# A change to a kernel

A Trainium2 kernel in Tile. Each change is traced through the code before it is run; then its result is given, and at the end why.

## The inputs

From the reference program:

~~~python
D_MODEL = 2048
BATCH = 1
SEQ = 256
DEPTH = 2
DEC_BATCH = 1
DEC_SEQ = 64
PAST_LEN = 256
CHUNK = 64
N_EVEN = (DEPTH + 1) // 2
N_ODD = DEPTH // 2
EPS = 1e-6
SSM_HEAD_DIM = 64
SSM_INNER = D_MODEL
SSM_HEADS = SSM_INNER // SSM_HEAD_DIM
SSM_GROUPS = 4
SSM_STATE = 128
SSM_CONV = 4
SSM_CONV_DIM = SSM_INNER + 2 * SSM_GROUPS * SSM_STATE
ATT_HEAD_DIM = 64
ATT_INNER = D_MODEL
ATT_HEADS = ATT_INNER // ATT_HEAD_DIM
ATT_KV_HEADS = 8
ATT_GROUP = ATT_HEADS // ATT_KV_HEADS
KV_DIM = ATT_KV_HEADS * ATT_HEAD_DIM
WINDOW = 128
CONV_WIDTH = 2 * D_MODEL
SHORT_CONV = 3
EVEN_PROJ = 2 * SSM_INNER + 2 * SSM_GROUPS * SSM_STATE + SSM_HEADS + 2 * ATT_INNER + 2 * KV_DIM
EVEN_MIX = SSM_INNER + ATT_INNER
kernel_name = "hybrid_ssd_swa_shortconv_stream_step"
_drawn_inputs = setup_inputs
def setup_inputs(seed: int = 0) -> dict:
    key = jax.random.key(seed)
    ks = jax.random.split(key, 32)
    def nrm(k, shape, s=1.0):
        return s * jax.random.normal(k, shape, jnp.float32)
    D = D_MODEL
    dt0 = jnp.exp(jax.random.uniform(ks[13], (N_EVEN, SSM_HEADS), jnp.float32, math.log(1e-3), math.log(1e-1)))
    return {
        'x_prompt': nrm(ks[0], (BATCH, SEQ, D)),
        'x_sample': nrm(ks[1], (DEC_BATCH, DEC_SEQ, D)),
        'c_prompt': nrm(ks[2], (BATCH, D)),
        'c_sample': nrm(ks[3], (DEC_BATCH, D)),
        'cache_k': nrm(ks[4], (N_EVEN, DEC_BATCH, WINDOW, ATT_KV_HEADS, ATT_HEAD_DIM)),
        'cache_v': nrm(ks[5], (N_EVEN, DEC_BATCH, WINDOW, ATT_KV_HEADS, ATT_HEAD_DIM)),
        'state_conv_a': nrm(ks[6], (N_EVEN, DEC_BATCH, SSM_CONV - 1, SSM_CONV_DIM)),
        'state_ssm': nrm(ks[7], (N_EVEN, DEC_BATCH, SSM_HEADS, SSM_HEAD_DIM, SSM_STATE), 0.1),
        'state_conv_c': nrm(ks[8], (N_ODD, DEC_BATCH, SHORT_CONV - 1, CONV_WIDTH)),
        'w_ada': nrm(ks[9], (DEPTH, D, 3 * D), D ** -0.5),
        'b_ada': nrm(ks[10], (DEPTH, 3 * D), 0.01),
        'norm_pre': 1.0 + nrm(ks[11], (DEPTH, D), 0.1),
        'norm_post': 1.0 + nrm(ks[12], (DEPTH, D), 0.1),
        'w_in_even': nrm(ks[14], (N_EVEN, D, EVEN_PROJ), D ** -0.5),
        'conv_a_w': nrm(ks[15], (N_EVEN, SSM_CONV, SSM_CONV_DIM), SSM_CONV ** -0.5),
        'conv_a_b': nrm(ks[16], (N_EVEN, SSM_CONV_DIM), 0.1),
        'dt_bias': dt0 + jnp.log(-jnp.expm1(-dt0)),
        'a_log': jnp.log(jax.random.uniform(ks[17], (N_EVEN, SSM_HEADS), jnp.float32, 1.0, 16.0)),
        'd_skip': 1.0 + nrm(ks[18], (N_EVEN, SSM_HEADS), 0.1),
        'norm_ssm': 1.0 + nrm(ks[19], (N_EVEN, SSM_INNER), 0.1),
        'sinks': nrm(ks[20], (N_EVEN, ATT_HEADS)),
        'w_out_even': nrm(ks[21], (N_EVEN, EVEN_MIX, D), EVEN_MIX ** -0.5),
        'w_in_odd': nrm(ks[22], (N_ODD, D, 4 * CONV_WIDTH), D ** -0.5),
        'conv_c_w': nrm(ks[23], (N_ODD, SHORT_CONV, CONV_WIDTH), SHORT_CONV ** -0.5),
        'w_out_odd': nrm(ks[24], (N_ODD, CONV_WIDTH, D), CONV_WIDTH ** -0.5),
    }
def setup_inputs(seed=0):
    import zlib
    import numpy as np
    out = dict(_drawn_inputs(seed))
    spreads = {}
    factors = {'sinks': 8.0}
    for name, (base, spread) in spreads.items():
        noise = np.random.default_rng([zlib.crc32(name.encode()), seed]).standard_normal(out[name].shape)
        drawn = base * np.exp(spread * noise) if base else spread * noise
        out[name] = __import__('jax').numpy.asarray(drawn.astype(out[name].dtype))
    for name, factor in factors.items():
        out[name] = (out[name] * factor).astype(out[name].dtype)
    return out
~~~

## The kernel

This version passes the check below.

~~~python
from contextlib import ExitStack
import concourse.bass as bass
import concourse.tile as tile
from concourse import mybir
from concourse.masks import make_identity
from concourse._compat import with_exitstack
F32 = mybir.dt.float32
F32R = mybir.dt.float32r
I32 = mybir.dt.int32
AF = mybir.ActivationFunctionType
ALU = mybir.AluOpType
AX = mybir.AxisListType
PSUM = bass.MemoryType.PSUM
D = 2048
KT = D // 128
TP, TS = 256, 64
T = TP + TS
NH = 32
NEG = -1.0e30
EPS = 1e-6
LOOK = 2
SPE = 18
AHEAD = 3
RATE_A, RATE_B, RATE_C, RATE_D = 0.55, 0.2, 0.6, 0.14
SEGS = ((0, 0, TP), (1, TP, T))
@with_exitstack
def hybrid_stream_step(ctx: ExitStack, tc: tile.TileContext, i, o):
    nc = tc.nc
    V, S, G, PE = nc.vector, nc.scalar, nc.gpsimd, nc.tensor
    const = ctx.enter_context(tc.tile_pool(name="const", bufs=1))
    wp = ctx.enter_context(tc.tile_pool(name="wp", bufs=3))
    act = ctx.enter_context(tc.tile_pool(name="act", bufs=21))
    psm = ctx.enter_context(tc.tile_pool(name="psm", bufs=3, space=PSUM))
    pss = ctx.enter_context(tc.tile_pool(name="pss", bufs=4, space=PSUM))
    psa = ctx.enter_context(tc.tile_pool(name="psa", bufs=1, space=PSUM))
    dram = ctx.enter_context(tc.tile_pool(name="dram", bufs=1, space=bass.MemoryType.DRAM))
    wk = ctx.enter_context(tc.tile_pool(name="wk", bufs=2))
    ev = ExitStack()
    sp = [ev.enter_context(tc.tile_pool(name="spe", bufs=SPE)), 512]
    def gtile(name, dt=F32):
        return act.tile([128, 4, T], dt, tag="G", name=name)
    def stile(shape, name):
        t = sp[0].tile([128, sp[1]], F32, tag="S", name=name)
        n = 1
        for d in shape[1:]:
            n *= d
        t = t[:, 0:n]
        if len(shape) == 3:
            t = t.rearrange("p (a b) -> p a b", a=shape[1])
        return t[0 : shape[0]]
    def mmps(name):
        return psm.tile([128, T], F32, tag="mm", name=name)
    def sps(shape, name):
        return pss.tile(shape, F32, tag="sm", name=name)
    def load(name, ap, pool=None, eng=None):
        t = (pool or const).tile(list(ap.shape), F32, name=name)
        (eng or nc.sync).dma_start(t, ap)
        return t
    cT = load("cT", i["cT"])
    xin = [gtile(f"x{g}") for g in range(4)]
    for g in range(4):
        nc.sync.dma_start(xin[g], i["xT"][:, 4 * g : 4 * g + 4, :])
    w0 = [act.tile([128, 4, 256], F32, tag="G", name=f"w0_{n}") for n in range(8)]
    for n in range(4):
        nc.sync.dma_start(w0[n], i["wada0"][n])
    early = [wp.tile([128, 16, 128], F32, tag="w", name=f"early{n}") for n in range(2)]
    for n in range(2):
        nc.sync.dma_start(early[n][:, 0:8, :], i["ws1"][0][n])
    for n in range(4, 8):
        nc.sync.dma_start(w0[n], i["wada0"][n])
    bada = load("bada", i["badaT"], eng=G)
    gpre = load("gpre", i["gpreT"], eng=G)
    gpost = load("gpost", i["gpostT"], eng=G)
    V.tensor_scalar(bada[:, :, 1, :], bada[:, :, 1, :], 1.0, None, op0=ALU.add)
    ident = const.tile([128, 128], F32, name="ident")
    make_identity(nc, ident)
    ones = const.tile([128, 128], F32, name="ones")
    V.memset(ones, 1.0)
    tri = const.tile([128, 128], F32, name="tri")
    G.affine_select(tri, ones, pattern=[[1, 128]], base=0, channel_multiplier=-1, compare_op=ALU.is_ge, fill=0.0)
    cs = const.tile([128, KT, 32], F32, name="cs")
    V.memset(cs, 0.0)
    S.activation(cs[:, :, 0:2], cT, AF.Silu)
    es = const.tile([128, 2, 32], F32, name="es")
    V.memset(es, 0.0)
    for s in range(2):
        V.memset(es[:, s, s : s + 1], 1.0)
    jobs, tasks, wait = [], [], [0]
    side = {"gen": None, "rate": 0.0, "due": 0.0}
    def tick():
        if side["gen"]:
            side["due"] += side["rate"]
            while side["due"] >= 1.0:
                side["due"] -= 1.0
                if next(side["gen"], None) is None:
                    side["gen"] = None
                    break
        if tasks:
            wait[0] -= 1
            if wait[0] <= 0:
                step()
    def step():
        w = next(tasks[0], None)
        if w is None:
            tasks.pop(0)
            w = 1
        wait[0] = w
    def run():
        for _ in jobs.pop(0)():
            tick()
    def flush():
        while jobs:
            run()
    def finish_tasks():
        while tasks:
            step()
    def finish_side():
        while side["gen"] and next(side["gen"], None) is not None:
            pass
        side["gen"] = None
    def split(dst_h, dst_l, src):
        S.activation(dst_h, src, AF.Copy)
        V.tensor_tensor(dst_l, src, dst_h.bitcast(F32), op=ALU.subtract)
    def block(src, name, entries, h):
        if early:
            w = early.pop(0)
        else:
            w = wp.tile([128, 16, 128], F32, tag="w", name=name)
            nc.sync.dma_start(w[:, 0 : len(entries), :], src)
        for hf in range(len(entries) // 8):
            wh = wp.tile([128, 8, 128], F32R, tag="wh", name=f"{name}h{hf}")
            wl = wp.tile([128, 8, 128], F32R, tag="wl", name=f"{name}l{hf}")
            split(wh, wl, w[:, 8 * hf : 8 * hf + 8, :])
            def mm(wh=wh, wl=wl, part=entries[8 * hf : 8 * hf + 8]):
                for n, (get, kt, st, en, then) in enumerate(part):
                    ps = get()
                    xh, xl = h[0][kt // 4][:, kt % 4, :], h[1][kt // 4][:, kt % 4, :]
                    PE.matmul(ps, lhsT=wh[:, n, :], rhs=xh, start=st, stop=False)
                    PE.matmul(ps, lhsT=wh[:, n, :], rhs=xl, start=False, stop=False)
                    PE.matmul(ps, lhsT=wl[:, n, :], rhs=xh, start=False, stop=en)
                    if then:
                        then(ps)
                    if n % 4 == 3:
                        yield
            jobs.append(mm)
            while len(jobs) > LOOK:
                run()
    def once(name, make=mmps):
        got = []
        def get():
            if not got:
                got.append(make(name))
            return got[0]
        return get
    def unit(src, name, h, then):
        get = once("p" + name)
        block(src, "w" + name, [(get, k, k == 0, k == 15, then if k == 15 else None) for k in range(16)], h)
    def pair(src, name, h, k0, then):
        en = []
        for n in range(2):
            get = once(f"p{name}{n}")
            en += [(get, k0 + k, k == 0, k == 7, then[n] if k == 7 else None) for k in range(8)]
        block(src, "w" + name, en, h)
    mod = [const.tile([128, 3, KT, 2], F32, name=f"mod{l}") for l in range(2)]
    ada_ps = {}
    def ada_pe(l, b, sub, make=None, end=True, raw=None):
        if sub == 0:
            ada_ps[b] = make(f"adap{b}")[:, 0:128] if make else psa.tile([128, 128], F32, tag="ada", name=f"adap{l}_{b}")
        ps = ada_ps[b]
        w = raw
        if raw is None:
            w = wp.tile([128, 4, 512], F32, tag="w", name=f"adaw{l}_{b}_{sub}")
            nc.sync.dma_start(w, i["wada"][l, b, sub])
        for k in range(4):
            kt = 4 * sub + k
            for q in range(4):
                PE.matmul(ps[32 * q : 32 * q + 32, :], lhsT=cs[:, kt, :],
                          rhs=(w[k] if raw else w[:, k, :])[:, 128 * q : 128 * q + 128],
                          start=kt == 0, stop=kt == 15)
        if sub == 3 and end:
            ada_end(l, b, ps)
    def ada_side(blocks):
        kts = [(l, b, kt) for l, b in blocks for kt in range(16)]
        raw = {}
        def fetch(n):
            if n < len(kts):
                l, b, kt = kts[n]
                raw[n] = stile([128, 512], f"adas{l}_{b}_{kt}")
                nc.sync.dma_start(raw[n], i["wada"][l, b, kt // 4, :, kt % 4, :])
        for n in range(AHEAD):
            fetch(n)
        yield 1
        acc = None
        for n, (l, b, kt) in enumerate(kts):
            fetch(n + AHEAD)
            w = raw.pop(n)
            if kt == 0:
                acc = [stile([128, 512], f"adac{l}_{b}_{s}") for s in range(2)]
            for s in range(2):
                c = cs[:, kt, s : s + 1]
                if kt == 0:
                    V.tensor_scalar(acc[s], w, c, None, op0=ALU.mult)
                else:
                    V.scalar_tensor_tensor(acc[s], w, c, acc[s], op0=ALU.mult, op1=ALU.add)
            if kt == 15:
                ps = psa.tile([128, 128], F32, tag="ada", name=f"adap{l}_{b}")
                for s in range(2):
                    for q in range(4):
                        PE.matmul(ps[32 * q : 32 * q + 32, :], lhsT=es[:, s, :],
                                  rhs=acc[s][:, 128 * q : 128 * q + 128], start=s == 0, stop=s == 1)
                ada_end(l, b, ps)
            yield 1
    def ada_end(l, b, ps, one=None):
        row = wk.tile([128, 128], F32, tag="arow", name=f"adar{l}_{b}_{one}")
        nr = 128 if one is None else 64
        S.activation(row[0:nr], ps[0:nr], AF.Copy)
        pt = sps([128, 128], f"adat{l}_{b}_{one}")
        PE.transpose(pt[:, 0:nr], row[0:nr], ident[0:nr, 0:nr])
        got = pt.rearrange("p (q s) -> p q s", q=4)[:, :, 0:2]
        if one is not None:
            for m in range(2):
                V.tensor_scalar(mod[0][:, m, one, :], got[:, m, :], bada[:, 0, m, one : one + 1],
                                gpre[:, 0, one : one + 1] if m else 1.0, op0=ALU.add, op1=ALU.mult)
        elif b < 8:
            dst = mod[l][:, 0:2, 2 * b : 2 * b + 2, :]
            bia = bada[:, l, 0:2, 2 * b : 2 * b + 2]
            V.tensor_tensor(dst, got.rearrange("p (m t) s -> p m t s", m=2),
                            bia.unsqueeze(3).to_broadcast([128, 2, 2, 2]), op=ALU.add)
            V.tensor_tensor(dst[:, 1], dst[:, 1],
                            gpre[:, l, 2 * b : 2 * b + 2].unsqueeze(2).to_broadcast([128, 2, 2]),
                            op=ALU.mult)
        else:
            t0 = 4 * (b - 8)
            dst = mod[l][:, 2, t0 : t0 + 4, :]
            V.tensor_tensor(dst, got, bada[:, l, 2, t0 : t0 + 4].unsqueeze(2).to_broadcast([128, 4, 2]),
                            op=ALU.add)
            V.tensor_tensor(dst, dst, gpost[:, l, t0 : t0 + 4].unsqueeze(2).to_broadcast([128, 4, 2]),
                            op=ALU.mult)
    TB = ((0, 0, 128), (128, 0, 128), (192, 64, 64))
    def rstd(ps, n, name, table=False):
        v = wk.tile([128, 3], F32, tag="rv", name=name + "v")
        vh = wk.tile([128, 3], F32, tag="rh", name=name + "h")
        y = wk.tile([128, 3], F32, tag="ry", name=name + "y")
        t = wk.tile([128, 3], F32, tag="rt", name=name + "t")
        V.tensor_scalar(v, ps, 1.0 / n, EPS, op0=ALU.mult, op1=ALU.add)
        V.tensor_scalar(vh, ps, -0.5 / n, -0.5 * EPS, op0=ALU.mult, op1=ALU.add)
        if table:
            S.activation(t, v, AF.Sqrt)
            V.reciprocal(y, t)
        else:
            V.tensor_scalar(t.bitcast(I32), v.bitcast(I32), 1, None, op0=ALU.logical_shift_right)
            V.tensor_scalar(y.bitcast(I32), t.bitcast(I32), -1.0, float(0x5F3759DF), op0=ALU.mult, op1=ALU.add)
        for _ in range(1 if table else 3):
            V.tensor_tensor(t, y, y, op=ALU.mult)
            V.tensor_tensor(t, t, vh, op=ALU.mult)
            V.scalar_tensor_tensor(y, t, 1.5, y, op0=ALU.add, op1=ALU.mult)
        dg = wk.tile([128, 3, 128], F32, tag="dg", name=name + "d", bufs=1)
        pb = sps([128, T], name + "b")
        for b, (t0, c0, n_) in enumerate(TB):
            V.tensor_scalar(dg[:, b, :], ident, y[:, b : b + 1], None, op0=ALU.mult)
            PE.matmul(pb[:, t0 + c0 : t0 + c0 + n_], lhsT=ones, rhs=dg[:, b, c0 : c0 + n_], start=True, stop=True)
        return pb
    def by_token(acc, name, one):
        ps = sps([128, 3], name)
        for b, (t0, _, _) in enumerate(TB):
            PE.matmul(ps[:, b : b + 1], lhsT=acc[:, t0 : t0 + 128], rhs=one, start=True, stop=True)
        return ps
    def sumsq(acc, t, first, name):
        sq = stile([128, T], name)
        S.activation(sq, t, AF.Square)
        if first:
            V.tensor_copy(acc, sq)
        else:
            V.tensor_tensor(acc, acc, sq, op=ALU.add)
    def modulate(xt, rs, l, k0, nk, h):
        for kt in range(k0, k0 + nk):
            g, k = kt // 4, kt % 4
            if k == 0:
                h[0].append(gtile(f"hh{l}_{g}", F32R))
                h[1].append(gtile(f"hl{l}_{g}", F32R))
            t = stile([128, T], f"mt{l}_{kt}")
            for s, a, b in SEGS:
                sc, sh = mod[l][:, 1, kt, s : s + 1], mod[l][:, 0, kt, s : s + 1]
                hi = h[0][g][:, k, a:b]
                V.scalar_tensor_tensor(t[:, a:b], xt[g][:, k, a:b], sc, rs[:, a:b], op0=ALU.mult, op1=ALU.mult)
                S.activation(hi, t[:, a:b], AF.Identity, bias=sh)
                V.scalar_tensor_tensor(h[1][g][:, k, a:b], t[:, a:b], sh, hi.bitcast(F32),
                                       op0=ALU.add, op1=ALU.subtract)
    first = [(0, b, sub) for b in range(8) for sub in range(4)]
    sums = [stile([128, T], f"ss{n}") for n in range(2)]
    for k in range(KT):
        sumsq(sums[k % 2], xin[k // 4][:, k % 4, :], k < 2, f"ss0_{k}")
    acc0 = sums[0]
    V.tensor_tensor(acc0, acc0, sums[1], op=ALU.add)
    rsb = stile([128, T], "rsb")
    S.activation(rsb, rstd(by_token(acc0, "ss0t", ones[:, 0:1]), D, "r0"), AF.Copy)
    del first[0:4]
    del first[-4:]
    def ada_first(t):
        ps = psa.tile([128, 128], F32, tag="ada", name=f"adaf{t}")
        for kt in range(16):
            for q in range(2):
                PE.matmul(ps[32 * q : 32 * q + 32, :], lhsT=cs[:, kt, :],
                          rhs=w0[4 * t + kt // 4][:, kt % 4, 128 * q : 128 * q + 128], start=kt == 0, stop=kt == 15)
        ada_end(0, 0, ps, t)
    ada_first(0)
    ep = ev.enter_context(tc.tile_pool(name="ep", bufs=1))
    kT = [stile([128, 448], f"kT{p}") for p in range(4)]
    vt = [stile([128 if n < 3 else 64, 512], f"vt{n}") for n in range(4)]
    for p in range(4):
        G.dma_start(kT[p][:, 256:384], i["cachekT"][:, p, :])
    G.dma_start(vt[2], i["cachev"])
    sinks = load("sinks", i["sinksT"], ep, G)
    cw = load("cw", i["convaw"], ep, G)
    cb = load("cb", i["convab"], ep, G)
    dskip = load("dskip", i["dskipT"], ep, G)
    nssm = load("nssm", i["normssm"], ep, G)
    dtb = load("dtb", i["dtb"], ep, G)
    cprev = load("cprev", i["cprev"], ep, G)
    alog = ep.tile([128, NH], F32, name="alog")
    G.dma_start(alog, i["alog"].to_broadcast([128, NH]))
    nca = ep.tile([128, 24, 2, 3], F32, name="nca")
    h0 = ([], [])
    acc = [gtile(f"acc{g}") for g in range(2)]
    qps = {p: act.tile([128, 5, 4, 64], F32, tag="G", name=f"q{p}") for p in range(2)}
    gps = {p: gtile(f"g{p}") for p in range(2)}
    PIECES = ((0, 1), (1, 1), (2, 2), (4, 4), (8, 4), (12, 4))
    def start_unit(n, ps, j):
        g, u = n // 4, n % 4
        if g < 2:
            a = dst = acc[g][:, u, :]
        elif g % 2 == 0:
            a = dst = qps[g // 2 - 1][:, :, u, :]
            ps = ps.rearrange("p (c t) -> p c t", c=5)
        else:
            a = dst = gps[g // 2 - 1][:, u, :]
        if j == 0:
            S.activation(a, ps, AF.Copy)
            return
        end = j == len(PIECES) - 1
        if end and g == 0:
            for s0, s1, d0 in ((0, 256, 0), (256, 320, 384)):
                V.tensor_tensor(kT[u][:, d0 : d0 + s1 - s0], ps[:, s0:s1], a[:, s0:s1], op=ALU.add)
            G.dma_start(o["nk"][:, u, 0, :], kT[u][:, 128:256])
            G.dma_start(o["nk"][:, u, 1, :], kT[u][:, 320:448])
            return
        if end and g == 1:
            dst = stile([128, T], f"vT{u}")
        V.tensor_tensor(dst, ps, a, op=ALU.add)
        if end and g == 1:
            for m, t0, nt in ((0, 0, 128), (1, 128, 128), (3, 256, 64)):
                pt = sps([128, 128], f"vp{u}_{m}")
                PE.transpose(pt[0:nt, :], dst[:, t0 : t0 + nt], ident)
                S.activation(vt[m][:, 128 * u : 128 * u + 128], pt[0:nt, :], AF.Copy)
    modulate(xin, rsb, 0, 0, 1, h0)
    for j, (k0, nk) in enumerate(PIECES):
        nxt = PIECES[j + 1] if j + 1 < len(PIECES) else None
        left = [2 * nxt[1] if nxt and j else 0]
        aside = j == len(PIECES) - 2
        if aside:
            left[0] -= 4
        if j == 1:
            side["gen"], side["rate"] = ada_side([(0, b) for b in range(7, 8)]), 0.24
        total = left[0]
        def then(n, ps, j=j, left=left, total=total, nxt=nxt):
            start_unit(n, ps, j)
            if j == 0 and n == 8:
                ada_first(1)
                modulate(xin, rsb, 0, 1, 1, h0)
            while left[0] and (total - left[0]) < total * (n + 1) / 19:
                ada_pe(*first.pop(0))
                left[0] -= 1
                if not left[0] and not aside:
                    modulate(xin, rsb, 0, *nxt, h0)
            if aside and n == 17:
                finish_side()
                modulate(xin, rsb, 0, *nxt, h0)
        src = i["ws1"][k0] if nk == 1 else i["ws2"] if nk == 2 else i["ws4"][k0 // 4 - 1]
        nu = 8 if nk == 1 else 16 // nk
        for g in range(24 // nu):
            en = []
            for u in range(nu):
                n = nu * g + u
                get = once(f"s{j}_{n}")
                en += [(get, k0 + k, k == 0, k == nk - 1,
                        (lambda ps, n=n, f=then: f(n, ps)) if k == nk - 1 else None) for k in range(nk)]
            block(src[g], f"ws{j}{g}", en, h0)
    side["gen"] = ada_side([(0, b) for b in range(8, 12)] + [(1, b) for b in range(5)])
    later = [(1, b, sub) for b in range(5, 8) for sub in range(4)]
    side["rate"] = RATE_A
    CH = (
        (0, 0, 64, 0, ((0, 64),)),
        (64, 0, 128, 0, ((0, 128),)),
        (128, 0, 192, 0, ((0, 128), (1, 64))),
        (192, 64, 192, 64, ((0, 128), (1, 128))),
        (256, 256, 192, 0, ((2, 128), (3, 64))),
    )
    yah, yal = [None] * 4, [None] * 4
    def attention(p):
        qp, gp = qps.pop(p), gps.pop(p)
        S.activation(gp, gp, AF.Silu)
        ya = gtile(f"ya{p}")
        sk = sinks[:, p, :]
        prs = {}
        def scores(c):
            q0, k0, nk, c0, vb = CH[c]
            nm = f"{p}_{c}"
            ss = [sps([128, 2, 256], f"s{nm}{h}") for h in range(2)]
            for u in range(2):
                for h in range(2):
                    PE.matmul(ss[h][:, u, 0:nk], lhsT=qp[64 * h : 64 * h + 64, c, 2 * u : 2 * u + 2, :],
                              rhs=kT[p][64 * h : 64 * h + 64, k0 : k0 + nk], start=True, stop=True)
            mx = wk.tile([128, 4], F32, tag="mx", bufs=4, name=f"mx{nm}")
            for h in range(2):
                V.tensor_reduce(mx[:, 2 * h : 2 * h + 2], ss[h][:, :, 0:nk], axis=AX.X, op=ALU.max)
            V.scalar_tensor_tensor(mx, mx, 0.125, sk, op0=ALU.mult, op1=ALU.max)
            V.tensor_scalar(mx, mx, -1.0, None, op0=ALU.mult)
            pe = wk.tile([128, 4], F32, tag="es", bufs=4, name=f"es{nm}")
            V.tensor_tensor(pe, sk, mx, op=ALU.add)
            pr = [stile([128, 2, 256], f"pr{nm}{h}") for h in range(2)]
            sm = wk.tile([128, 4], F32, tag="sum", bufs=4, name=f"sum{nm}")
            for u in range(4):
                S.activation(pr[u // 2][:, u % 2, c0 : c0 + nk], ss[u // 2][:, u % 2, 0:nk], AF.Exp,
                             bias=mx[:, u : u + 1], scale=0.125, accum_out=sm[:, u : u + 1])
            S.activation(pe, pe, AF.Exp)
            if c0:
                for h in range(2):
                    G.memset(pr[h][:, :, 0:c0], 0.0)
            V.tensor_tensor(sm, sm, pe, op=ALU.add)
            V.reciprocal(sm, sm)
            for h in range(2):
                V.tensor_tensor(pr[h][:, :, c0 : c0 + nk], pr[h][:, :, c0 : c0 + nk],
                                sm[:, 2 * h : 2 * h + 2].unsqueeze(2).to_broadcast([128, 2, nk]), op=ALU.mult)
            prs[c] = pr
        def turn(c):
            pr = prs.pop(c)
            pts = []
            for n, (_, kk) in enumerate(CH[c][4]):
                pp = sps([128, 4, 128], f"pt{p}_{c}{n}")
                for u in range(4):
                    PE.transpose(pp[0:kk, u, :], pr[u // 2][:, u % 2, 128 * n : 128 * n + kk], ident)
                pt = stile([128, 4, 128], f"pts{p}_{c}{n}")
                (S.activation(pt[0:kk], pp[0:kk], AF.Copy) if n == 0 else V.tensor_copy(pt[0:kk], pp[0:kk]))
                pts.append(pt)
            prs[c] = pts
        def values(c):
            pts, q0, vb = prs.pop(c), CH[c][0], CH[c][4]
            po = sps([128, 4, 64], f"o{p}_{c}")
            for n, (b, kk) in enumerate(vb):
                for h in range(2):
                    d0 = 128 * p + 64 * h
                    PE.matmul(po[64 * h : 64 * h + 64], lhsT=vt[b][0:kk, d0 : d0 + 64],
                              rhs=pts[n][0:kk, 2 * h : 2 * h + 2, :], start=n == 0, stop=n == len(vb) - 1)
            V.tensor_tensor(ya[:, :, q0 : q0 + 64], po, gp[:, :, q0 : q0 + 64], op=ALU.mult)
        for n in range(7):
            if n < 5:
                scores(n)
            yield 1
            if n >= 2:
                values(n - 2)
            yield 1
            if 1 <= n < 6:
                turn(n - 1)
            yield 1
        yah[p], yal[p] = gtile(f"yah{p}", F32R), gtile(f"yal{p}", F32R)
        split(yah[p], yal[p], ya)
    wie = i["wie"]
    flush()
    G.dma_start(o["nv"][0], vt[1])
    G.dma_start(o["nv"][1, 0:64], vt[2][64:128, :])
    G.dma_start(o["nv"][1, 64:128], vt[3])
    tasks += [attention(0), attention(1)]
    for p in range(2, 4):
        qps[p] = act.tile([128, 5, 4, 64], F32, tag="G", name=f"q{p}")
        gps[p] = gtile(f"g{p}")
        for r in range(8):
            def then(ps, p=p, r=r):
                if r < 4:
                    S.activation(qps[p][:, :, r, :], ps.rearrange("p (c t) -> p c t", c=5), AF.Copy)
                else:
                    S.activation(gps[p][:, r - 4, :], ps, AF.Copy)
                if r == 7:
                    tasks.append(attention(p))
            unit(wie[8 * p - 16 + r], f"q{p}{r}", h0, then)
    BL = ((0, 128), (128, 128), (256, 64))
    acs_b = dram.tile([3, NH, 128], F32, name="acs_b")
    acs_t = dram.tile([NH, T], F32, name="acs_t")
    dt = ep.tile([128, 3, NH], F32, name="dt")
    acum = ep.tile([128, 3, NH], F32, name="acum")
    te = ep.tile([128, 3, NH], F32, name="te")
    dec = ep.tile([128, 3, NH], F32, name="dec")
    def steps(ps):
        dtr = stile([32, T], "dtr")
        V.tensor_scalar(dtr, ps[0:32, :], dtb[:, 0:1], None, op0=ALU.add)
        tasks.append(time_steps(dtr))
    def time_steps(dtr):
        yield 1
        pd = sps([128, 3, NH], "dtp")
        V.memset(dt, 0.0)
        for b, (t0, nt) in enumerate(BL):
            PE.transpose(pd[0:nt, b, :], dtr[:, t0 : t0 + nt], ident[0:32, 0:32])
            V.tensor_copy(dt[0:nt, b, :], pd[0:nt, b, :])
        yield 1
        e_ = stile([128, 3, NH], "spe")
        s_ = stile([128, 3, NH], "sps")
        q_ = stile([128, 3, NH], "spq")
        S.activation(e_, dt, AF.Abs)
        S.activation(e_, e_, AF.Exp, scale=-1.0)
        V.tensor_scalar(s_, e_, 2.0, None, op0=ALU.add)
        V.reciprocal(s_, s_)
        V.tensor_tensor(s_, s_, e_, op=ALU.mult)
        V.tensor_tensor(q_, s_, s_, op=ALU.mult)
        V.tensor_scalar(e_, q_, 2.0 / 17, 2.0 / 15, op0=ALU.mult, op1=ALU.add)
        for n in (13, 11, 9, 7, 5, 3, 1):
            V.tensor_tensor(e_, e_, q_, op=ALU.mult)
            V.tensor_scalar(e_, e_, 2.0 / n, None, op0=ALU.add)
        V.tensor_tensor(e_, e_, s_, op=ALU.mult)
        V.scalar_tensor_tensor(dt, dt, 0.0, e_, op0=ALU.max, op1=ALU.add)
        ealog = stile([128, NH], "ealog")
        S.activation(ealog, alog, AF.Exp)
        dta = stile([128, 3, NH], "dta")
        V.scalar_tensor_tensor(dta, dt, -1.0, ealog.unsqueeze(1).to_broadcast([128, 3, NH]),
                               op0=ALU.mult, op1=ALU.mult)
        V.memset(dta[64:128, 2, :], 0.0)
        yield 5
        acp = sps([128, 2, 3, NH], "acp")
        PE.matmul(acp[:, 0], lhsT=tri, rhs=dta, start=True, stop=True)
        PE.matmul(acp[:, 1], lhsT=ones, rhs=dta, start=True, stop=True)
        V.tensor_copy(acum, acp[:, 0])
        V.tensor_tensor(te, acp[:, 1], acum, op=ALU.subtract)
        S.activation(te, te, AF.Exp)
        S.activation(dec, acp[:, 1], AF.Exp)
        V.tensor_scalar(acum, acum, -1.0, None, op0=ALU.mult)
        atp = sps([32, T], "atp")
        for b, (t0, nt) in enumerate(BL):
            PE.matmul(atp[:, t0 : t0 + nt], lhsT=dta[0:nt, b, :], rhs=tri[0:nt, 0:nt], start=True, stop=True)
        at = stile([32, T], "acumT")
        V.tensor_copy(at, atp)
        G.dma_start(acs_t, at)
        for b, (t0, nt) in enumerate(BL):
            G.dma_start(acs_b[b, :, 0:nt], at[:, t0 : t0 + nt])
    unit(wie[16], "dt", h0, steps)
    bTs, cTs, xss, zs = {}, {}, {}, {}
    def conv(ci, dst):
        def then(ps):
            xp = stile([128, 326], f"xp{ci}")
            G.memset(xp[:, 0:3], 0.0)
            G.tensor_copy(xp[:, 259:262], cprev[:, ci, :])
            S.activation(xp[:, 3:259], ps[:, 0:256], AF.Copy)
            S.activation(xp[:, 262:326], ps[:, 256:320], AF.Copy)
            G.tensor_copy(nca[:, ci, 0, :], xp[:, 256:259])
            G.tensor_copy(nca[:, ci, 1, :], xp[:, 323:326])
            cv = stile([128, 323], f"cv{ci}")
            S.activation(cv, xp[:, 0:323], AF.Identity, scale=cw[:, ci, 0:1], bias=cb[:, ci : ci + 1])
            for n in range(1, 3):
                V.scalar_tensor_tensor(cv, xp[:, n : n + 323], cw[:, ci, n : n + 1], cv, op0=ALU.mult, op1=ALU.add)
            for d0, c0, n in ((0, 0, 256), (256, 259, 64)):
                V.scalar_tensor_tensor(dst[:, d0 : d0 + n], xp[:, c0 + 3 : c0 + 3 + n], cw[:, ci, 3:4],
                                       cv[:, c0 : c0 + n], op0=ALU.mult, op1=ALU.add)
        return then
    ysh, ysl = [None] * 4, [None] * 4
    def ssd(g):
        bT, cT_, xs, z = bTs.pop(g), cTs.pop(g), xss.pop(g), zs.pop(g)
        hs = slice(8 * g, 8 * g + 8)
        sgs, xds, xws, bts, hst = {}, {}, {}, {}, [None]
        y = gtile(f"y{g}")
        def fetch(b):
            t0, nt = BL[b]
            sgs[b] = [stile([128, 4, 128], f"sg{g}_{b}{n}")[0:nt, :, 0:nt] for n in range(2)]
            for n in range(2):
                sg = sgs[b][n]
                h0_ = 8 * g + 4 * n
                G.dma_start(sg, acs_b[b : b + 1, h0_ : h0_ + 4, 0:nt].to_broadcast([nt, 4, nt]))
                G.affine_select(sg, sg, pattern=[[0, 4], [1, nt]], base=0, channel_multiplier=-1,
                                compare_op=ALU.is_ge, fill=NEG)
        def decay(b):
            nt = BL[b][1]
            for n in range(2):
                for h in range(4):
                    hd = 8 * g + 4 * n + h
                    S.activation(sgs[b][n][:, h, :], sgs[b][n][:, h, :], AF.Exp, bias=acum[0:nt, b, hd : hd + 1])
        def inputs(b):
            t0, nt = BL[b]
            nm = f"{g}_{b}"
            bc = [nt, 8, 64]
            px = sps([128, 8, 64], "px" + nm)
            for n in range(4):
                PE.transpose(px[0:nt, 2 * n : 2 * n + 2, :], xs[:, n, t0 : t0 + nt], ident)
            xds[b] = stile([128, 8, 64], "xd" + nm)[0:nt]
            V.tensor_tensor(xds[b], px[0:nt], dt[0:nt, b, hs].unsqueeze(2).to_broadcast(bc), op=ALU.mult)
            xws[b] = stile([128, 8, 64], "xw" + nm)[0:nt]
            V.tensor_tensor(xws[b], xds[b], te[0:nt, b, hs].unsqueeze(2).to_broadcast(bc), op=ALU.mult)
            pb = sps([128, 128], "pb" + nm)
            PE.transpose(pb[0:nt], bT[:, t0 : t0 + nt], ident)
            bts[b] = wk.tile([128, 128], F32, tag="bt", name="bt" + nm)
            S.activation(bts[b][0:nt], pb[0:nt], AF.Copy)
        def mix(b):
            t0, nt = BL[b]
            pcb = sps([128, 128], f"cb{g}_{b}")
            PE.matmul(pcb[0:nt, 0:nt], lhsT=bT[:, t0 : t0 + nt], rhs=cT_[:, t0 : t0 + nt], start=True, stop=True)
            for sg in sgs[b]:
                V.tensor_tensor(sg, sg, pcb[0:nt, 0:nt].unsqueeze(1).to_broadcast([nt, 4, nt]), op=ALU.mult)
        def outputs(b):
            t0, nt = BL[b]
            xd, sg = xds.pop(b), sgs.pop(b)
            yc = y[:, :, t0 : t0 + nt]
            if b == 2:
                hst[0] = stile([128, 8, 64], f"hs{g}")
                G.dma_start(hst[0], i["ssmT"][:, hs, :])
            if b:
                po = sps([128, 4, 128], f"yo{g}_{b}")[:, :, 0:nt]
                for n in range(4):
                    PE.matmul(po[:, n, :], lhsT=hst[0][:, 2 * n : 2 * n + 2, :], rhs=cT_[:, t0 : t0 + nt],
                              start=True, stop=True)
                for n in range(2):
                    V.tensor_tensor(yc[:, 2 * n : 2 * n + 2], po[:, 2 * n : 2 * n + 2],
                                    ea[n][:, :, t0 - 128 : t0 - 128 + nt], op=ALU.mult)
            pd = sps([128, 4, 128], f"yd{g}_{b}")[:, :, 0:nt]
            for h in range(8):
                PE.matmul(pd[64 * (h % 2) : 64 * (h % 2) + 64, h // 2, :], lhsT=xd[:, h, :],
                          rhs=sg[h // 4][:, h % 4, :], start=True, stop=True)
            if b:
                V.tensor_tensor(yc, yc, pd, op=ALU.add)
            else:
                S.activation(yc, pd, AF.Copy)
        def states(b):
            nt = BL[b][1]
            pst = sps([128, 8, 64], f"st{g}_{b}")
            PE.matmul(pst, lhsT=bts.pop(b)[0:nt, :], rhs=xws.pop(b), start=True, stop=True)
            hn = stile([128, 8, 64], f"h{g}_{b}")
            if b:
                V.tensor_tensor(hn, hst[0], dec[:, b, hs].unsqueeze(2).to_broadcast([128, 8, 64]), op=ALU.mult)
                V.tensor_tensor(hn, hn, pst, op=ALU.add)
                G.dma_start(o["nssm"][:, b - 1, hs, :], hn)
            else:
                S.activation(hn, pst, AF.Copy)
            hst[0] = hn
        fetch(0)
        ea = [stile([128, 2, 192], f"ea{g}{n}") for n in range(2)]
        av = acs_t.rearrange("(c two) t -> two c t", two=2)
        for n in range(2):
            for h in range(2):
                G.dma_start(ea[n][64 * h : 64 * h + 64],
                            av[h : h + 1, 4 * g + 2 * n : 4 * g + 2 * n + 2, 128:T].to_broadcast([64, 2, 192]))
        S.activation(bT, bT, AF.Silu)
        S.activation(cT_, cT_, AF.Silu)
        S.activation(xs, xs, AF.Silu)
        S.activation(z, z, AF.Silu)
        inputs(0)
        yield 2
        fetch(1)
        yield 3
        decay(0)
        yield 1
        for n in range(2):
            S.activation(ea[n], ea[n], AF.Exp)
        mix(0)
        yield 1
        states(0)
        yield 1
        inputs(1)
        yield 1
        decay(1)
        outputs(0)
        yield 2
        fetch(2)
        mix(1)
        yield 2
        outputs(1)
        yield 1
        states(1)
        yield 1
        inputs(2)
        yield 1
        decay(2)
        yield 1
        mix(2)
        yield 2
        outputs(2)
        yield 1
        states(2)
        yield 1
        acc = stile([128, T], f"sa{g}")
        for n in range(4):
            V.scalar_tensor_tensor(y[:, n, :], xs[:, n, :], dskip[:, 4 * g + n : 4 * g + n + 1], y[:, n, :],
                                   op0=ALU.mult, op1=ALU.add)
            V.tensor_tensor(y[:, n, :], y[:, n, :], z[:, n, :], op=ALU.mult)
            sumsq(acc, y[:, n, :], n == 0, f"sa{g}{n}")
            yield 1
        yield 4
        rs = rstd(by_token(acc, f"sat{g}", ones[:, 0:1]), 512, f"rg{g}")
        yield 2
        ysh[g], ysl[g] = gtile(f"ysh{g}", F32R), gtile(f"ysl{g}", F32R)
        for n in range(4):
            V.scalar_tensor_tensor(y[:, n, :], y[:, n, :], nssm[:, 4 * g + n : 4 * g + n + 1], rs,
                                   op0=ALU.mult, op1=ALU.mult)
            split(ysh[g][:, n, :], ysl[g][:, n, :], y[:, n, :])
            if n == 1:
                yield 1
    woe = i["woe"]
    ot = [None] * 4
    def group_z(g):
        zs[g] = gtile(f"z{g}")
        for n in range(4):
            unit(wie[17 + 10 * g + n], f"z{g}{n}", h0,
                 lambda ps, g=g, n=n: S.activation(zs[g][:, n, :], ps, AF.Copy))
    def group_xbc(g):
        bTs[g], cTs[g], xss[g] = stile([128, T], f"bT{g}"), stile([128, T], f"cT{g}"), gtile(f"xs{g}")
        for n in range(6):
            f = conv(16 + g, bTs[g]) if n == 0 else conv(20 + g, cTs[g]) if n == 1 else conv(4 * g + n - 2, xss[g][:, n - 2, :])
            def then(ps, f=f, n=n):
                f(ps)
                if n == 5:
                    tasks.append(ssd(g))
            unit(wie[21 + 10 * g + n], f"x{g}{n}", h0, then)
    group_z(0)
    ya = (yah, yal)
    for n in range(KT):
        def then(ps, n=n):
            if n % 4 == 0:
                ot[n // 4] = gtile(f"o{n // 4}")
            S.activation(ot[n // 4][:, n % 4, :], ps, AF.Copy)
        if n == 0:
            jobs.append(lambda: iter(finish_tasks() or ()))
        unit(woe[n], f"oa{n}", ya, then)
    side["rate"] = RATE_B
    group_xbc(0)
    for g in range(1, 4):
        group_z(g)
        group_xbc(g)
    facc = wk.tile([128, T], F32, tag="facc", name="facc0", bufs=1)
    def close(n, l, ps):
        t = ot[n // 4][:, n % 4, :]
        V.tensor_tensor(t, ps, t, op=ALU.add)
        sumsq(facc, t, n == 0, f"fq{l}{n}")
        if n == KT - 3:
            S.activation(wk.tile([128, 1], F32, tag="rt", name=f"table{l}"), facc[:, 0:1], AF.Sqrt)
        for s, a, b in SEGS:
            S.activation(t[:, a:b], t[:, a:b], AF.Identity, scale=mod[l][:, 2, n, s : s + 1])
    def add(n, ps):
        t = ot[n // 4][:, n % 4, :]
        V.tensor_tensor(t, ps, t, op=ALU.add)
    ys = (ysh, ysl)
    for m in range(8):
        pair(i["wos"][0, m], f"os{m}", ys, 0, [lambda ps, n=2 * m + u: add(n, ps) for u in range(2)])
        if m == 0:
            side["rate"] = RATE_C
    jobs.append(lambda: iter(finish_tasks() or ()))
    xr = [gtile(f"xr{g}") for g in range(4)]
    for g in range(4):
        G.dma_start(xr[g], i["xT"][:, 4 * g : 4 * g + 4, :])
    for m in range(8):
        pair(i["wos"][1, m], f"ot{m}", ys, 8, [lambda ps, n=2 * m + u: close(n, 0, ps) for u in range(2)])
        if m in (0, 1, 2, 4, 6):
            ada_pe(*later.pop(0), make=mmps, end=True)
    finish_side()
    flush()
    G.dma_start(o["nca"], nca)
    ev.close()
    od = ctx.enter_context(tc.tile_pool(name="od", bufs=1))
    sp[:] = ctx.enter_context(tc.tile_pool(name="spo", bufs=11)), 512
    x1 = [od.tile([128, 4, T], F32, name=f"x1_{g}") for g in range(4)]
    ccw = load("ccw", i["convcw"], od, G)
    cprevc = load("cprevc", i["cprevc"], od, G)
    ncc = od.tile([128, 32, 2, 2], F32, name="ncc")
    def residual(l, xs, each, by):
        pe = [n for n in range(KT) if by[n] is PE]
        pa = {n: (mmps if m < 3 else lambda name: sps([128, T], name))(f"pa{n}") for m, n in enumerate(pe)}
        def start(ns):
            for n in ns:
                PE.matmul(pa[n], lhsT=ident, rhs=xs[n // 4][:, n % 4, :], start=True, stop=False)
        start(pe[0:2])
        sums = by_token(facc, f"rp{l}t", ones[:, 0:1])
        start(pe[2:])
        more(3)
        rs = rstd(sums, D, f"rp{l}", True)
        for n in range(KT):
            g, k = n // 4, n % 4
            t = ot[g][:, k, :]
            V.tensor_tensor(t, t, rs, op=ALU.mult)
            if n in pa:
                PE.matmul(pa[n], lhsT=ident, rhs=t, start=False, stop=True)
                S.activation(x1[g][:, k, :], pa[n], AF.Copy)
            else:
                by[n].tensor_tensor(x1[g][:, k, :], xs[g][:, k, :], t, op=ALU.add)
            each(n, x1[g][:, k, :])
    wio = i["wio"]
    yo = ([None] * 4, [None] * 4)
    live = {}
    def channels(c, n, ps):
        if n == 0:
            live["u"] = stile([128, T], f"u{c}")
            S.activation(live["u"], ps, AF.Copy)
        elif n == 1:
            u = live["u"]
            xp = stile([128, 324], f"cp{c}")
            G.memset(xp[:, 0:2], 0.0)
            G.tensor_copy(xp[:, 258:260], cprevc[:, c, :])
            V.tensor_tensor(xp[:, 2:258], ps[:, 0:256], u[:, 0:256], op=ALU.mult)
            V.tensor_tensor(xp[:, 260:324], ps[:, 256:320], u[:, 256:320], op=ALU.mult)
            G.tensor_copy(ncc[:, c, 0, :], xp[:, 256:258])
            G.tensor_copy(ncc[:, c, 1, :], xp[:, 322:324])
            cv = live["cv"] = stile([128, 322], f"cc{c}")
            V.tensor_scalar(cv, xp[:, 0:322], ccw[:, c, 0:1], None, op0=ALU.mult)
            for m in range(1, 3):
                V.scalar_tensor_tensor(cv, xp[:, m : m + 322], ccw[:, c, m : m + 1], cv, op0=ALU.mult, op1=ALU.add)
        elif n == 2:
            sg = live["sg"] = stile([128, T], f"sgg{c}")
            S.activation(sg, ps, AF.Silu)
            V.tensor_tensor(sg[:, 0:256], sg[:, 0:256], live["cv"][:, 0:256], op=ALU.mult)
            V.tensor_tensor(sg[:, 256:320], sg[:, 256:320], live["cv"][:, 258:322], op=ALU.mult)
        else:
            sg = live["sg"]
            V.tensor_tensor(sg, ps, sg, op=ALU.mult)
            split(yo[0][c // 4 % 4][:, c % 4, :], yo[1][c // 4 % 4][:, c % 4, :], sg)
    h1 = ([], [])
    p4 = [once(f"c0{n}", mmps if n < 2 else lambda name: sps([128, T], name)) for n in range(4)]
    def wc_block(j):
        en = []
        for n in range(4):
            en += [(p4[n], 4 * j + k, j == 0 and k == 0, j == 3 and k == 3,
                    (lambda ps, n=n: channels(0, n, ps)) if j == 3 and k == 3 else None) for k in range(4)]
        block(i["wc"][j], f"wc{j}", en, h1)
    pq = mmps("x1s")
    def square(n, t):
        sq = stile([128, T], f"x1q{n}")
        S.activation(sq, t, AF.Square)
        PE.matmul(pq, lhsT=ones, rhs=sq, start=n == 0, stop=n == KT - 1)
    def more(n=1):
        for _ in range(n):
            if later:
                ada_pe(*later.pop(0), make=mmps, end=False)
    more(1)
    residual(0, xr, square, [V, G] * 8)
    wc_block(0)
    row = stile([1, T], "x1row")
    V.tensor_copy(row, pq[0:1, :])
    sums = by_token(row, "r1t", ones[0:1, 0:1])
    more(3)
    rs = rstd(sums, D, "r1", True)
    assert not later
    for b in (6, 7):
        ada_end(1, b, ada_ps[b])
    modulate(x1, rs, 1, 0, 4, h1)
    side["gen"] = ada_side([(1, b) for b in range(8, 12)])
    side["rate"] = RATE_D
    for c in range(32):
        if c % 4 == 0:
            def fresh(c=c):
                for m in range(2):
                    yo[m][c // 4 % 4] = gtile(f"y{m}{c}", F32R)
                return iter(())
            jobs.append(fresh)
        if c == 0:
            for j in range(1, 4):
                wc_block(j)
                modulate(x1, rs, 1, 4 * j, 4, h1)
        else:
            for n in range(4):
                unit(wio[c - 1, n], f"c{c}{n}", h1, lambda ps, c=c, n=n: channels(c, n, ps))
        if c == 15:
            for n in range(KT):
                def then(ps, n=n):
                    if n % 4 == 0:
                        ot[n // 4] = gtile(f"oo{n // 4}")
                    S.activation(ot[n // 4][:, n % 4, :], ps, AF.Copy)
                unit(i["woo"][n, 0], f"od{n}", yo, then)
    facc = wk.tile([128, T], F32, tag="facc", name="facc1", bufs=1)
    jobs.append(lambda: iter(finish_side() or ()))
    for n in range(KT):
        unit(i["woo"][n, 1], f"oe{n}", yo, lambda ps, n=n: close(n, 1, ps))
    flush()
    G.dma_start(o["ncc"], ncc)
    def store(n, t):
        if n >= 12:
            nc.sync.dma_start(o["y"][:, n : n + 1, :], x1[3][:, n - 12 : n - 11, :])
        elif n % 2:
            nc.sync.dma_start(o["y"][:, n - 1 : n + 1, :], x1[n // 4][:, n % 4 - 1 : n % 4 + 1, :])
    residual(1, x1, store, [PE, G, V, G] * 3 + [PE, G, G, V])
def _layout(a):
    import numpy as np
    c = np.ascontiguousarray
    a = {k: np.asarray(v) for k, v in a.items()}
    def units(w, cols):
        k = w.shape[0] // 128
        return c(w.reshape(k, 128, w.shape[1])[:, :, cols].transpose(2, 1, 0, 3))
    def byfeat(v, *shape):
        return c(v.reshape(*shape, -1, 128).transpose(len(shape) + 1, *range(len(shape) + 1)))
    r = {}
    x = np.concatenate([a["x_prompt"][0], a["x_sample"][0]], 0)
    r["xT"] = c(x.reshape(T, KT, 128).transpose(2, 1, 0))
    cc = np.concatenate([a["c_prompt"], a["c_sample"]], 0)
    r["cT"] = c(cc.reshape(2, KT, 128).transpose(2, 1, 0))
    tiles = [[2 * b, 2 * b + 1, 16 + 2 * b, 17 + 2 * b] for b in range(8)]
    tiles += [[32 + 4 * b + n for n in range(4)] for b in range(4)]
    w = a["w_ada"].reshape(2, 4, 4, 128, 48, 128)
    r["wada"] = c(w[:, :, :, :, tiles, :].transpose(0, 4, 1, 3, 2, 5, 6)).reshape(2, 12, 4, 128, 4, 512)
    r["wada0"] = c(np.stack([w[0][:, :, :, [t, 16 + t], :] for t in range(2)]).transpose(0, 1, 3, 2, 4, 5)).reshape(
        8, 128, 4, 256)
    r["badaT"] = byfeat(a["b_ada"], 2, 3)
    r["gpreT"] = byfeat(a["norm_pre"], 2)
    r["gpostT"] = byfeat(a["norm_post"], 2)
    i128 = np.arange(128)
    z0, x0, d0 = 0, 2048, 2048 + 3072
    q0 = d0 + 32
    k0, v0, g0 = q0 + 2048, q0 + 2560, q0 + 3072
    d64 = np.arange(64)
    head = lambda p, rr: np.concatenate([((2 * p + h) * 4 + rr) * 64 + d64 for h in range(2)])
    cols = [k0 + 128 * p + i128 for p in range(4)] + [v0 + 128 * p + i128 for p in range(4)]
    for p in range(4):
        cols += [q0 + head(p, rr) for rr in range(4)] + [g0 + head(p, rr) for rr in range(4)]
    pad = a["w_in_even"].shape[2]
    cols += [np.concatenate([d0 + np.arange(32), np.full(96, pad)])]
    for g in range(4):
        cols += [z0 + 128 * (4 * g + n) + i128 for n in range(4)]
        cols += [x0 + 2048 + 128 * g + i128, x0 + 2560 + 128 * g + i128]
        cols += [x0 + 128 * (4 * g + n) + i128 for n in range(4)]
    wi = np.concatenate([a["w_in_even"][0], np.zeros((D, 1), np.float32)], 1)
    def pieces(w, nk):
        n = 16 // nk
        return w.reshape(-1, n, 128, n, nk, 128).transpose(3, 0, 2, 1, 4, 5).reshape(n, -1, 128, 16, 128)
    wu = units(wi, np.array(cols))
    r["ws1"] = c(wu[:24].reshape(3, 8, 128, 16, 128).transpose(3, 0, 2, 1, 4)[:2])
    r["ws2"] = c(pieces(wu[:24], 2)[1])
    r["ws4"] = c(pieces(wu[:24], 4)[1:])
    r["wie"] = wu[24:]
    r["sinksT"] = c(np.repeat(a["sinks"][0].reshape(4, 2, 2, 2, 1), 64, 4).transpose(3, 4, 0, 1, 2)).reshape(128, 4, 4)
    r["convaw"] = c(a["conv_a_w"][0].reshape(4, 24, 128).transpose(2, 1, 0))
    r["convab"] = c(a["conv_a_b"][0].reshape(24, 128).T)
    r["cprev"] = c(a["state_conv_a"][0, 0].reshape(3, 24, 128).transpose(2, 1, 0))
    r["dskipT"] = c(np.repeat(a["d_skip"][0], 64).reshape(16, 128).T)
    r["normssm"] = c(a["norm_ssm"][0].reshape(16, 128).T)
    r["dtb"] = c(a["dt_bias"].reshape(32, 1))
    r["alog"] = c(a["a_log"].reshape(1, 32))
    r["cachekT"] = c(a["cache_k"][0, 0].reshape(128, 4, 128).transpose(2, 1, 0))
    r["cachev"] = c(a["cache_v"][0, 0].reshape(128, 512))
    r["ssmT"] = c(a["state_ssm"][0, 0].transpose(2, 0, 1))
    wo = a["w_out_even"][0]
    rows = np.concatenate([2048 + head(p, rr) for p in range(4) for rr in range(4)])
    n16 = np.arange(D).reshape(16, 128)
    r["woe"] = units(wo[rows], n16)
    r["wos"] = c(pieces(units(wo[:2048], n16), 8))
    kinds = np.arange(16384).reshape(4, 32, 128)[[0, 2, 3, 1]].transpose(1, 0, 2).reshape(128, 128)
    wu = units(a["w_in_odd"][0], kinds)
    r["wio"] = wu[4:].reshape(31, 4, 128, 16, 128)
    r["wc"] = c(pieces(wu[0:4], 4)[:, 0])
    r["convcw"] = c(a["conv_c_w"][0].reshape(3, 32, 128).transpose(2, 1, 0))
    r["cprevc"] = c(a["state_conv_c"][0, 0].reshape(2, 32, 128).transpose(2, 1, 0))
    wo = a["w_out_odd"][0]
    r["woo"] = np.stack([units(wo[:2048], n16), units(wo[2048:], n16)], 1)
    return r
_OUTS = {
    "y": (128, KT, T),
    "nk": (128, 4, 2, 128),
    "nv": (2, 128, 512),
    "nca": (128, 24, 2, 3),
    "nssm": (128, 2, NH, 64),
    "ncc": (128, 32, 2, 2),
}
def kernel(**inputs):
    import numpy as np
    import concourse.bacc as bacc
    from concourse.bass_utils import run_bass_kernel_spmd
    nc = bacc.Bacc("TRN2", target_bir_lowering=False, num_devices=1)
    arrays = _layout(inputs)
    ins = {n: nc.dram_tensor(f"in_{n}", a.shape, F32, kind="ExternalInput").ap() for n, a in arrays.items()}
    outs = {n: nc.dram_tensor(f"out_{n}", s, F32, kind="ExternalOutput").ap() for n, s in _OUTS.items()}
    with tile.TileContext(nc) as tc:
        hybrid_stream_step(tc, ins, outs)
    res = run_bass_kernel_spmd(nc, [{f"in_{n}": a for n, a in arrays.items()}], core_ids=[0])
    r = {n: np.asarray(res.results[0][f"out_{n}"]) for n in _OUTS}
    c = np.ascontiguousarray
    y = r["y"].transpose(2, 1, 0).reshape(T, D)
    nk = r["nk"].transpose(2, 3, 1, 0).reshape(2, 1, 1, 128, 8, 64)
    nv = r["nv"].reshape(2, 1, 1, 128, 8, 64)
    nca = r["nca"].transpose(2, 3, 1, 0).reshape(2, 1, 1, 3, 3072)
    nssm = r["nssm"].transpose(1, 2, 3, 0).reshape(2, 1, 1, 32, 64, 128)
    ncc = r["ncc"].transpose(2, 3, 1, 0).reshape(2, 1, 1, 2, 4096)
    first, second = ([c(v[s]) for v in (nk, nv, nca, nssm, ncc)] for s in range(2))
    return (c(y[None, :TP]), c(y[None, TP:]), *first, *second)
~~~

## The check

Each version is built for the chip and then run in the instruction-level simulator with its race detector on. The run must end, and the outputs must be finite and agree with the reference within bounds. A version can fail by a data race, a semaphore race, a deadlock, NaN or inf, wrong values, a read of memory that it has not written, or a refusal by the build. The simulator fills memory that was never written with NaN and refuses most reads of bytes that still belong to an earlier tile. Tile gives a tile its slot at its first write; tiles of one tag take their slots in the order in which the code first writes them, while other ready work may be reordered; a deadlock over slots is found when the kernel is built.

## Change 1, to the kernel above

~~~diff
--- before.py
+++ after.py
@@ -295,7 +295,7 @@
     rsb = stile([128, T], "rsb")
     S.activation(rsb, rstd(by_token(acc0, "ss0t", ones[:, 0:1]), D, "r0"), AF.Copy)
     del first[0:4]
-    del first[-4:]
+    del first[-8:]
     def ada_first(t):
         ps = psa.tile([128, 128], F32, tag="ada", name=f"adaf{t}")
         for kt in range(16):
@@ -358,9 +358,9 @@
         left = [2 * nxt[1] if nxt and j else 0]
         aside = j == len(PIECES) - 2
         if aside:
-            left[0] -= 4
+            left[0] -= 8
         if j == 1:
-            side["gen"], side["rate"] = ada_side([(0, b) for b in range(7, 8)]), 0.24
+            side["gen"], side["rate"] = ada_side([(0, b) for b in range(6, 8)]), 0.5
         total = left[0]
         def then(n, ps, j=j, left=left, total=total, nxt=nxt):
             start_unit(n, ps, j)
~~~

### Trace

1. The hunks.
 - `del first[-8:]` replaces `del first[-4:]`. The list of `(0, b, sub)` jobs for `ada_pe` now also loses b = 6.
 - `left[0] -= 8` replaces `-= 4`. This is the count of `ada_pe` calls in the `aside` piece, j = 4.
 - `ada_side([(0, b) for b in range(6, 8)])` at rate 0.5 replaces one block at 0.24. It touches tag "S" (`adas`, `adac`), the `psa` tag "ada" (bufs=1), tag "arow" and tag "sm".

2. Counts. `first` starts with 32 entries; `del first[0:4]` drops b = 0 and the new line drops b = 6, 7, which leaves 20 (b = 1..5). `left` is 0 for j = 0, 4 for j = 1, 8 for j = 2, 8 for j = 3, 8 − 8 = 0 for j = 4, and 0 for j = 5. The sum is 20, so no pop meets an empty list.

3. Does every `modulate` find its `mod[0]` columns? Block b fills kt 2b and 2b+1. j = 1 does b = 1 and then modulates kt 2, 3; j = 2 does b = 2, 3 for kt 4..7; j = 3 does b = 4, 5 for kt 8..11. At j = 4 `left[0]` is 0, so the while loop is skipped, and `if aside and n == 17:` calls `finish_side()` before it modulates kt 12..15. Blocks 6 and 7 are in code by then. This closes.

4. Tag "S", 18 slots. Held through this phase: four `kT`, four `vt` and `rsb`, nine in all. The side work holds at most four `adas` tiles and two `adac` tiles, or four `adac` around the block change: 8 of the remaining 9, with the `mt` tiles short-lived. No shortage shows by count.

5. Tag "ada" has one slot. `ada_pe` takes it at sub 0 and gives it up only after `ada_end` at sub 3 has copied `ps` into `row`. `ada_side` takes it at `if kt == 15`. Can the side's first block end while an `ada_pe` block is open? The tick on which it ends has to be counted.

6. `run` calls `tick` after each yield, and `mm` yields every four entries. When `side["gen"]` is set at the top of j = 1, two j = 0 jobs remain (LOOK = 2), which give ticks 1–4. j = 1: three 8-entry blocks, ticks 5–10. j = 2: three 16-entry blocks, ticks 11–22. j = 3: six 16-entry blocks, ticks 23–46, one unit n per tick, since nk = 4. So tick 23 follows n = 0 and tick 34 follows n = 11.
 At rate 0.5 the generator advances every second tick, exactly. Advance 1 reaches the first `yield 1`; advance 2 does kts[0]; advance 17 does kts[15], which is b = 6, kt = 15. That is tick 34.

7. State of `ada_pe` at tick 34. In j = 3 `total` is 8, and a call is made while the calls done are below 8(n+1)/19. At n = 9 this is 4.21, so the fifth call is made: b = 5, sub 0, which opens the "ada" tile. At n = 11 it is 5.05, so the sixth call is made: b = 5, sub 1. Sub 2 waits for n = 14 (6.32) and sub 3 for n = 16 (7.16). The tile of b = 5 is therefore open at tick 34.

8. Could reordering save it by running subs 2 and 3 ahead of the blocked side matmul? Those matmuls write a tile that already has its slot, so they may go ahead. The release still needs `S.activation(row[0:nr], ps[0:nr], AF.Copy)` for b = 5. That `row` is a tag "arow" tile, written in code after the `row` of the side's `ada_end(0, 6, ps)`. Tiles of one tag are first written in code order, so row 5 waits for row 6. Row 6 reads the side's `ps`, whose first write waits for the single "ada" slot, and that slot waits for row 5 to read `adap0_5`. The cycle is closed whatever order PE takes; the two "arow" slots do not break it.

9. Comparison with the version before. At 0.24 the seventeenth advance falls at tick 71, while n = 17 of j = 4 comes at tick 64, so `finish_side()` drove the last steps. Its four `ada_pe` calls were done by n = 14 (4·15/19 = 3.16). No tile was open there, so the count agrees with a pass.

10. The remaining place: b = 7 ends in j = 4, where no `ada_pe` call is made, so it meets no open tile. The later side work runs beside `ada_pe(..., make=mmps)`, which does not use `psa`.

11. Forecast: the values and counts would be right, but block 6 of the side work asks for the one "ada" slot between subs 1 and 2 of block 5. The order of tag "arow" makes that wait circular on every schedule. The build should report a deadlock over slots.

Verdict before the run: it deadlocks (chance of passing: 4 in 100).

### Result

The version deadlocked.

~~~text
DeadlockException: Deadlock detected!
Tile adap0_6_1522 (needed by I-1523, InstMatmult from kernel.py::209) is waiting for a slot of tag 'ada' of pool 'psa' (bufs=1); all of that tag's slots are held by adap0_5_1445.
Tile ws41h1_1871 (needed by I-1873, InstActivation from kernel.py::122) is waiting for a slot of tag 'wh' of pool 'wp' (bufs=3); all of that tag's slots are held by ws40h0_1761, ws40h1_1797, ws41h0_1835.
Tile s4_3_1889 (needed by I-1890, InstMatmult from kernel.py::138) is waiting for a slot of tag 'mm' of pool 'psm' (bufs=3); all of that tag's slots are held by s4_0_1839, s4_1_1853, s4_2_1875.
Tile ws44_2055 (needed by I-2056, InstDMACopy from kernel.py::129) is waiting for a slot of tag 'w' of pool 'wp' (bufs=3); all of that tag's slots are held by ws41_1833, ws42_1907, ws43_1981.
If the tiles on a line above must be live at the same time, raise bufs= for their tag or give some of them another tag.
  line 968, in kernel: with tile.TileContext(nc) as tc:
~~~

## Trying a fix

Steps 6 to 8 found this. `adap0_6_1522`, needed by the matmul I-1523, is the tile of the side's b = 6 at tick 34. `adap0_5_1445` is block 5, open between subs 1 and 3 and holding the only `ada` slot. The `wh`, `mm` and `w` lines are the queue behind it. Rate 0.5 chose that tick; a lower rate moves it and keeps both blocks on the side.

~~~diff
--- before.py
+++ after.py
@@ -361,5 +361,5 @@
             left[0] -= 8
         if j == 1:
-            side["gen"], side["rate"] = ada_side([(0, b) for b in range(6, 8)]), 0.5
+            side["gen"], side["rate"] = ada_side([(0, b) for b in range(6, 8)]), 0.4
         total = left[0]
         def then(n, ps, j=j, left=left, total=total, nxt=nxt):
~~~

Block 5 runs sub 3 at n = 16 of j = 3, before tick 39. At rate 0.4 advance 17 falls at tick 43, four ticks clear, and j = 4 opens no `ada_pe` tile. By tick 63 there are 25 advances, so `finish_side()` drives the last eight kts of b = 7 before the modulate of kt 12..15. The `S` peak stays at 17 of 18. The risk is a second fault hidden behind the deadlock, such as slot order during that longer finish. Chance of passing: 90 in 100.

The patched version passed the check.

The pass confirms that moving the side's slot request past block 5 cures the deadlock for the check; the patched version was not run on a chip. Both blocks stay on the side, but `finish_side()` runs half of block 7 in one burst. "The `S` peak stays at 17 of 18" is false: with three `vt` tiles unwritten, six held plus eight side tiles make 14, apart from short-lived tiles. The tick margin stays implicit.

## Why change 1 failed

The deciding rule is stated slot order: tiles of one tag are first written in code order, and a one-slot tag passes on only when its holder's last access, write or read, has finished. The "arow" edge is likely, since the message does not print that tag.

Before the change, `finish_side()` at n = 17 of j = 4 drove the last two steps of the side's only block, b = 7, after that piece's four `ada_pe` calls had ended, so no main-loop tile was open.

On a chip. The build stops while the instructions are being ordered, so no program exists and nothing reaches a chip.

The trace in hindsight. The forecast was right; steps 6 to 8 decided it.

Step 4 is false in "four `kT`, four `vt` and `rsb`, nine in all": a slot is given at first write, and `vt[0]`, `vt[1]` and `vt[3]` are first written only in j = 5. Six are held in j = 3: four `kT`, `vt[2]` and `rsb`. The corrected sum leaves more room.

The patched version shows that two side blocks were not in themselves the fault; the tick at which the first of them ended was.

To carry over. When a change shifts side work that shares a tag with the main loop, count the tick at which it first writes that tag. If the main loop's open tiles hold every slot there in code order, check that the remaining uses of at least one of them can run without waiting for the side's tile, also through the first-write order of another tag.
